# A change to a kernel

A Trainium2 kernel in Tile. Each change is traced through the code before it is run; then its result is given, and at the end why.

## The inputs

From the reference program:

~~~python
D_MODEL = 1024
BATCH = 1
SEQ = 256
DEPTH = 2
DEC_BATCH = 8
DEC_SEQ = 4
PAST_LEN = 2048
PAGE_SIZE = 128
N_MIXERS = 2
N_GDN_LAYERS = (DEPTH + 1) // 2
N_SSM_LAYERS = DEPTH // 2
CONV_WIDTH = 4
EPS = 1e-6
GDN_QK_HEADS = 8
GDN_V_HEADS = 16
GDN_HEAD_DIM = 128
GDN_QK_DIM = GDN_QK_HEADS * GDN_HEAD_DIM
GDN_V_DIM = GDN_V_HEADS * GDN_HEAD_DIM
GDN_CONV_DIM = 2 * GDN_QK_DIM + GDN_V_DIM
GDN_PROJ = GDN_CONV_DIM + GDN_V_DIM + 2 * GDN_V_HEADS
GDN_CHUNK = 64
SSM_D_INNER = 2 * D_MODEL
SSM_HEAD_DIM = 64
SSM_HEADS = SSM_D_INNER // SSM_HEAD_DIM
SSM_GROUPS = 4
SSM_STATE = 128
SSM_CONV_DIM = SSM_D_INNER + 2 * SSM_GROUPS * SSM_STATE
SSM_PROJ = SSM_D_INNER + SSM_CONV_DIM + SSM_HEADS
SSM_CHUNK = 64
FFN_HIDDEN = ((-(-8 * D_MODEL // 3) + 255) // 256) * 256
kernel_name = "hybrid_gdn_ssd_adaln_decode_step"
~~~

The reference program's inputs, by name, type and shape:

~~~text
x_prompt: float32 [1, 256, 1024]
x_sample: float32 [8, 4, 1024]
c_prompt: float32 [1, 1024]
c_sample: float32 [8, 1024]
state_gdn: float32 [1, 8, 16, 128, 128]
state_gdn_conv: float32 [1, 8, 3, 4096]
state_ssm: float32 [1, 8, 32, 64, 128]
state_ssm_conv: float32 [1, 8, 3, 3072]
w_mod: float32 [2, 1024, 6144]
b_mod: float32 [2, 6144]
norm_mix: float32 [2, 1024]
norm_ffn: float32 [2, 1024]
norm_final: float32 [1024]
gdn_w_in: float32 [1, 1024, 6176]
gdn_conv_w: float32 [1, 4, 4096]
gdn_a_log: float32 [1, 16]
gdn_dt_bias: float32 [1, 16]
gdn_norm: float32 [1, 128]
gdn_w_out: float32 [1, 2048, 1024]
ssm_w_in: float32 [1, 1024, 5152]
ssm_conv_w: float32 [1, 4, 3072]
ssm_conv_b: float32 [1, 3072]
ssm_a_log: float32 [1, 32]
ssm_dt_bias: float32 [1, 32]
ssm_d: float32 [1, 32]
ssm_norm: float32 [1, 2048]
ssm_w_out: float32 [1, 2048, 1024]
ffn_w_gate_up: float32 [2, 1024, 5632]
ffn_w_down: float32 [2, 2816, 1024]
~~~

## The kernel

This version passes the check below. Parts that the changes do not touch are left out, as marked.

~~~python
from contextlib import ExitStack, contextmanager
import concourse.bass as bass
import concourse.tile as tile
from concourse import mybir
from concourse._compat import with_exitstack
F32 = mybir.dt.float32
F32R = mybir.dt.float32r
I32 = mybir.dt.int32
AF = mybir.ActivationFunctionType
ALU = mybir.AluOpType
ADD, SUB, MUL, MIN, MAX = ALU.add, ALU.subtract, ALU.mult, ALU.min, ALU.max
P = 128
NP_ = 256
NS = 32
NT = NP_ + NS
NB = 8
DM = 1024
KD = DM // P
# ... lines 19 to 22 left out
def tile_hybrid_step(ctx: ExitStack, tc: tile.TileContext, I, O):
# ... lines 24 to 26 left out
    wp = ctx.enter_context(tc.tile_pool(name="wp", bufs=1))
    psd = ctx.enter_context(tc.tile_pool(name="psd", bufs=3, space=bass.MemoryType.PSUM))
    psm = ctx.enter_context(tc.tile_pool(name="psm", bufs=2, space=bass.MemoryType.PSUM))
    half = []
    pss = ctx.enter_context(tc.tile_pool(name="pss", bufs=1, space=bass.MemoryType.PSUM))
    dram = ctx.enter_context(tc.tile_pool(name="dram", bufs=1, space=bass.MemoryType.DRAM))
    def pm(shape, name, tag="f"):
        if tag == "m" and half:
            if len(half) == 1:
                half.append(psm.tile([P, 512], F32, tag="m", name=name))
                t = half[1][:, 0:256]
            else:
                t = half.pop()[:, 256:512]
# ... lines 40 to 50 left out
    def mm(out, lhsT, rhs, start=True, stop=True):
        return T.matmul(out, lhsT=lhsT, rhs=rhs, start=start, stop=stop)
    def burst(calls):
        first = calls[0]()
        with tc.issue_after(first.ins), tc.high_priority(offset=4000):
# ... lines 56 to 65 left out
            return S.activation(out=out, in_=a, func=f, bias=bias, scale=scale)
        else:
            return S.activation(out=out, in_=a, func=f, bias=bias, scale=scale, accum_out=accum)
    def cp(out, a):
        S.activation(out=out, in_=a, func=AF.Copy)
    ident = const.tile([P, P], F32, name="ident")
    ones = const.tile([P, P], F32, name="ones")
    triU = const.tile([P, P], F32, name="triU")
    mKQ = const.tile([P, 2, P], F32, name="mKQ")
    mS = const.tile([P, 2, P], F32, name="mS")
    lstS = const.tile([P, P], F32, name="lstS")
    strict32 = const.tile([P, 32], F32, name="strict32")
    eps = const.tile([P, 1], F32, name="eps")
    def sel(ap, pattern, base, cm, op=ALU.is_ge, fill=0.0):
        G.affine_select(out=ap, in_=ap, pattern=pattern, compare_op=op, fill=fill, base=base,
                        channel_multiplier=cm)
    G.memset(ident, 0.0)
    sel(ident, [[-1, P]], 0, 1, ALU.not_equal, 1.0)
    csT = const.tile([P, KD, 32], F32, name="csT")
    G.memset(csT, 0.0)
    G.memset(ones, 1.0)
    G.memset(eps, EPS)
    G.memset(triU, 1.0)
    sel(triU, [[1, P]], 0, -1)
    G.memset(mKQ, 1.0)
    sel(mKQ[:, 1, :], [[1, P]], 0, -1)
    sel(mKQ[:, 0, :].rearrange("p (b i) -> p b i", i=32), [[32, 4], [0, 32]], -1, -1)
    G.memset(mS, 1.0)
    G.memset(lstS, 1.0)
    for m, b0, c0, c1 in ((mS[:, 0, :], -1, 1, -1), (mS[:, 1, :], 0, 1, -1), (lstS[:, :], -1, -1, 1)):
        mv = m.rearrange("p (b t) -> p b t", t=4)
        sel(m, [[c0, P]], b0, c1)
        sel(mv, [[-4, 32], [0, 4]], 0, 1)
        sel(mv, [[4, 32], [0, 4]], 3, -1)
    lastS = const.tile([P, P], F32, name="lastS")
    G.memset(lastS, 1.0)
    sel(lastS, [[0, P]], -127, 1)
    G.memset(strict32, 1.0)
    for b in range(4):
        sel(strict32[32 * b:32 * b + 32], [[1, 32]], -1, -1)
    x = const.tile([P, KD, NT], F32, name="x")
    hh = const.tile([P, KD, NT], F32R, name="hh")
    hl = const.tile([P, KD, NT], F32R, name="hl")
    vT = [const.tile([P, P], F32, name=f"vT{i}") for i in range(4)]
    bmodT = vT[0][:, 0:96].rearrange("p (l s k) -> p l s k", l=2, s=6)
    nmix = lambda l: vT[0][:, 96 + 8 * l:104 + 8 * l]
    nffn = lambda l: vT[0][:, 112 + 8 * l:120 + 8 * l]
    nfin = vT[2][:, 120:128]
    cwg = vT[1].rearrange("p (w r) -> p w r", w=4)
    cws = vT[2][:, 0:120].rearrange("p (w r) -> p w r", w=5)
    nwssm = vT[3][:, 0:16]
    nwg = vT[3][:, 16:17]
    def raw_tile(name):
# ... lines 119 to 129 stand in the diff
                burst([lambda q=q, k=k, r=r_: mm(pmod[32 * q:32 * q + 32, :], csT[:, k, :], r[:, 256 * q:256 * q + 256],
# ... lines 131 to 137 stand in the diff
        pt = pm([P, 2, P], "pt")
        for h in range(2):
            T.transpose(pt[:, h, :], mt[:, h * P:(h + 1) * P], ident)
        tt(m.rearrange("p (q h) r -> p h q r", h=2),
           pt.rearrange("p h (q r) -> p h q r", q=4)[:, :, :, 0:9],
           bmodT[:, l, s, :].rearrange("p (q h) -> p h q", h=2).unsqueeze(3).to_broadcast([P, 2, 4, 9]), ADD)
        if s in (1, 4):
            nw = nmix(l) if s == 1 else nffn(l)
            stt(m, m, 1.0, nw.unsqueeze(2).to_broadcast([P, KD, 9]), ADD, MUL)
        yield
    mod = {(l, s): const.tile([P, KD, 9], F32, name=f"modT{l}{s}") for l in range(2) for s in range(6)}
    todo = []
    def queue_mods(l, ss_):
        for s in ss_:
            todo.append(mod_steps(l, s, mod[l, s]))
    done = [0]
    def fill(n=1):
        while n > 0 and todo:
            try:
                next(todo[0])
                n -= 1
                done[0] += 1
            except StopIteration:
                todo.pop(0)
    def ensure(rounds):
        fill(8 * rounds - done[0])
    neaS = const.tile([P, 32], F32, name="neaS")
    lnw = const.tile([P, 1], F32, name="lnw")
    class Norm:
        def add(self, k):
            if k == 0:
                self.acc = wp.tile([P, NT], F32, tag="acc", name="acc", bufs=1)
                act(self.acc, x[:, k, :], AF.Square)
                return
            sq = sqt("sq")
            act(sq, x[:, k, :], AF.Square)
            if k < KD - 1:
                tt(self.acc, self.acc, sq, ADD)
                if k == 3:
                    act(lnw, self.acc[:, 0:1], AF.Ln, bias=eps)
                return
            self.ss = pm([P, NT], "ss", "f" if half else "m")
            mm(self.ss, ones, self.acc, stop=False)
            self.mm = mm(self.ss, ones, sq, start=False)
        def rstd(self):
            r = wp.tile([P, NT], F32, tag="rs", name="rs", bufs=1)
            act(r, self.ss, AF.Ln, bias=eps, scale=1.0 / DM)
            act(r, r, AF.Exp, scale=-0.5)
            return r
        def apply(self, A, B, u=None, W=None, c0=0, at=()):
            r = None if u is not None else self.rstd()
            t = sqt("hs")[:, 0:256].rearrange("p (k t) -> p k t", k=KD)
            t4 = t.rearrange("p k (b t) -> p k b t", t=4)
            xs = (x if u is None else u)[:, :, NP_:NT].rearrange("p k (b t) -> p k b t", t=4)
            bc = lambda a: a[:, :, 1:9].unsqueeze(3).to_broadcast([P, KD, NB, 4])
            tt(t4, xs, bc(A), MUL)
            if u is None:
                tt(t, t, r[:, NP_:NT].unsqueeze(1).to_broadcast([P, KD, NS]), MUL)
            tt(t4, t4, bc(B), ADD)
            cp(hh[:, :, NP_:NT], t)
            tt(hl[:, :, NP_:NT], t, hh[:, :, NP_:NT].bitcast(F32), SUB)
            for k in range(KD):
                for i, a_ in enumerate(at):
                    if a_ == k:
                        load_early(W, c0, 4 * i, 4)
                if u is None:
                    v = sqt("hu")[:, 0:NP_]
                    stt(v, x[:, k, 0:NP_], A[:, k, 0:1], r[:, 0:NP_], MUL, MUL)
                    h = act(hh[:, k, 0:NP_], v, AF.Identity, bias=B[:, k, 0:1])
                    last = stt(hl[:, k, 0:NP_], v, B[:, k, 0:1], hh[:, k, 0:NP_].bitcast(F32), ADD, SUB)
                else:
                    v = u[:, k, 0:NP_]
                    ts(v, v, A[:, k, 0:1], B[:, k, 0:1], MUL, ADD)
                    cp(hh[:, k, 0:NP_], v)
                    tt(hl[:, k, 0:NP_], v, hh[:, k, 0:NP_].bitcast(F32), SUB)
            if u is None:
                self.after = [h, last]
        @contextmanager
        def behind(self):
            with tc.issue_after(self.after[0].ins), tc.issue_after(self.after[1].ins), \
                    tc.issue_after(self.mm.ins):
# ... lines 219 to 225 left out
    def chunk_load(W, c0, k0, nk, off=100):
        r = raw_tile("rw")
        n = nk * 256
        SY.dma_start(r[:, :n].rearrange("p (k c) -> p k c", c=256),
                     W[k0 * P:(k0 + nk) * P, c0:c0 + 256].rearrange("(k p) c -> p k c", p=P))
# ... lines 231 to 236 left out
    early = {}
    def load_early(W, c0, k0, nk):
        early[c0, k0] = chunk_load(W, c0, k0, nk, 0)
    def dense_chunk(ps, W, c0, k0, nk, kr, xh, xl):
        wh, wl = early.pop((c0, k0), None) or chunk_load(W, c0, k0, nk)
        for m in range(2):
            for k in range(nk):
                o = k * 256 + m * P
                kk = k0 + k
# ... lines 246 to 249 left out
    def dense_g(ps, W, c0, nK, xh, xl):
        ps.extend(psd.tile([P, NT], F32, tag="d", name="pd") for _ in range(2))
        for k0 in range(0, nK, 4):
            yield from dense_chunk(ps, W, c0, k0, min(4, nK - k0), (0, nK), xh, xl)
# ... lines 254 to 289 left out
    def mods(n):
        for _ in range(n):
            fill(1)
# ... lines 293 to 296 left out
    def plan(text, kinds):
        gens, n = [], 0
        for w in text.split():
            make, steps = kinds[w[0]]
            gens.append(make(int(w[1:])))
            n += steps or int(w[1:])
        return chain_gens(*gens), n
    def load32(W, c0):
        r = raw_tile("rw32")
        rv = r[:, :KD * 32].rearrange("p (k c) -> p k c", c=32)
        SY.dma_start(rv, W[:, c0:c0 + 32].rearrange("(k p) c -> p k c", p=P))
        wh = wp.tile([P, 1024], F32R, tag="wh", name="wh32", bufs=4)
        wl = wp.tile([P, 1024], F32R, tag="wl", name="wl32", bufs=2)
        G.memset(wh.bitcast(F32), 0.0)
        G.memset(wl.bitcast(F32), 0.0)
        whv = wh.rearrange("p (k c) -> p k c", c=P)
        wlv = wl.rearrange("p (k c) -> p k c", c=P)
        cp(whv[:, :, 0:32], rv)
        tt(wlv[:, :, 0:32], rv, whv[:, :, 0:32].bitcast(F32), SUB)
        return whv, wlv
    def dense32(W, c0, xh, xl):
        ps = psd.tile([P, NT], F32, tag="d", name="pd")
        whv, wlv = early.pop((c0, 32), None) or load32(W, c0)
        for k in range(KD):
            mm(ps, whv[:, k, :], xh[:, k, :], start=(k == 0), stop=False)
            mm(ps, wlv[:, k, :], xh[:, k, :], start=False, stop=False)
            mm(ps, whv[:, k, :], xl[:, k, :], start=False, stop=(k == KD - 1))
# ... lines 324 to 431 left out
    def out_proj(W, parts, nK, xh, xl, gt, nrm):
        for k0s in parts:
            ks = range(k0s[0], k0s[1], 4)
            wide = 2 if k0s[1] < nK and len(parts) == 2 and k0s[1] == 12 else 1
            for p0 in range(0, 4, wide):
# ... lines 437 to 440 left out
                for k0 in ks:
                    for p_ in pairs:
                        for m, _ in enumerate(dense_chunk(ps[p_], W, 256 * p_, k0, min(4, k0s[1] - k0), k0s, xh, xl)):
                            if k0 == ks[-1]:
                                with tc.high_priority(offset=100 if nrm is final[0] else 0):
                                    residual(2 * p_ + m, ps[p_][m], gt)
                                if k0s[1] == nK:
                                    nrm.add(2 * p_ + m)
                            yield
    def gdn(gt1, nrm):
        W = I["gdn_w_in"][0]
        gst = ExitStack()
        half.append(0)
        gp = gst.enter_context(tc.tile_pool(name="gp", bufs=1))
        sp = gst.enter_context(tc.tile_pool(name="gsp", bufs=2))
# ... lines 456 to 459 left out
        S.dma_start(dtb, I["gdn_dt_bias"][0].partition_broadcast(P))
        S.dma_start(nea, I["gdn_a_log"][0].partition_broadcast(P))
        S.dma_start(neaS, I["ssm_a_log"][0].partition_broadcast(P))
# ... lines 463 to 562 left out
        cv = Conv(sp, cwg, I["state_gdn_conv"][0], 32, O[3][0, 0], O[7][0], False)
# ... lines 564 to 566 left out
        def z_pair(j):
            r, q = j // 4, j % 4
            ps = []
            yield from dense_g(ps, W, 4096 + j * 256, KD, hh, hl)
# ... lines 571 to 575 left out
        def q_pair(p_):
            ps = []
            yield from dense_g(ps, W, p_ * 256, KD, hh, hl)
# ... lines 579 to 589 left out
        def v_pair(j):
            r, q = j // 4, j % 4
            ps = []
            yield from dense_g(ps, W, 2048 + j * 256, KD, hh, hl)
            vf = []
            for e in range(2):
                vf.append(sp.tile([P, 256], F32, tag="kf", name="vf"))
# ... lines 597 to 605 left out
        def s0_products(r, km):
# ... lines 607 to 614 left out
            for b in range(NB):
                s0 = raw_tile("s0")
                SY.dma_start(s0.rearrange("p (h v) -> p h v", h=8),
                             I["state_gdn"][0, b, 8 * r:8 * r + 8].rearrange("h k v -> k h v"))
# ... lines 619 to 624 left out
        with tc.tile_pool(name="gp1", bufs=1) as p1:
# ... lines 626 to 636 left out
            with tc.issue_after(eD.ins):
# ... lines 638 to 641 left out
            def k_pair(p_):
                ps = []
                yield from dense_g(ps, W, 1024 + p_ * 256, KD, hh, hl)
                kf = []
                for m in range(2):
                    j = 2 * p_ + m
                    kf.append(sp.tile([P, 256], F32, tag="kf", name="kf"))
# ... lines 649 to 660 left out
            w1, n1 = plan("k0 q0 k1 k3 q1 k2 q2 q3", dict(k=(k_pair, 7), q=(q_pair, 5), z=(z_pair, 5), v=(v_pair, 7)))
# ... lines 662 to 782 left out
        def scan(j):
            vt, zs = vts.pop(j), zss.pop(j)
            PP, U, Kd = pres.pop(j)
# ... lines 786 to 889 left out
            tt(epA[:, r], t2, p, SUB)
            po = apply_n([cb[:, e, :] for e in range(2)], epA[:, r])
            yield
            tt(qo, po, qo, ADD)
            oss = p2.tile([P, 2], F32, tag="soss", name="soss")
            for e in range(2):
                act(junk, qo[:, e, :], AF.Square, accum=oss[:, e:e + 1])
            ts(oss, oss, rq2[:, 16 + r:17 + r], 1.0 / P, MUL, MUL)
            ts(oss, oss, EPS, None, ADD)
            rr = p2.tile([P, 2], F32, tag="srr", name="srr")
            newton_rsqrt(p2, rr, oss, 2, "n2")
            ts(rr, rr, rq[:, 16 + r:17 + r], None, MUL)
            pO = pm([P, 2, P], "spO")
            for e in range(2):
                ts(qo[:, e, :], qo[:, e, :], rr[:, e:e + 1], None, MUL)
                T.transpose(pO[:, e, :], qo[:, e, :], ident)
            yield
            zv = zsm[:, r].rearrange("p e q t -> p (e q t)")
            stt(zv, pO.rearrange("p e t -> p (e t)"), nwg, zv, MUL, MUL)
            yield
        def sample_out(r, qs):
            for q in qs:
                oh, ol = ogt[4 * r + q]
                og = zsm[:, r, :, q, :]
                cp(oh[:, :, NP_:NT], og)
                tt(ol[:, :, NP_:NT], og, oh[:, :, NP_:NT].bitcast(F32), SUB)
            yield
        def seq(*g):
            return chain_gens(*g)
        class OV:
            def __init__(self, i):
                self.i = i
            def __getitem__(self, k):
                return ogt[k[1] // 2][self.i][:, k[1] % 2, :]
        proj = out_proj(I["gdn_w_out"][0], ((0, 8), (8, 16)), 16, OV(0), OV(1), gt1, nrm)
        run = lambda g: [None for _ in g]
        run(pre(0))
        fk = dict(v=(v_pair, 7), z=(z_pair, 5), m=(mods, 0), s=(sample, 9), p=(lambda n: take(proj, n), 0),
                  o=(lambda n: sample_out(n // 100, range(n // 10 % 10, n % 10)), 1))
        for j, (line, more) in enumerate((
                ("v2 m4 v3", 3),
                ("v4 m1 m3 z4", 6),
                ("m4 s0 v5", -2),
                ("m2 z5 v6", -1),
                ("v7 z6 m1 o004", 1),
                ("z7 p4 m1 s1", 0),
                ("m4 p5", 3),
                ("p1 o102 m3 p6 m1 o123", -1))):
            fl, n = plan(line, fk)
            weave((scan(j), 14), (pre(j + 1) if j < 7 else None, 13), (fl, n + more))
        run(sample_out(1, range(3, 4)))
        ensure(3)
# ... lines 942 to 947 stand in the diff
        ah = fp.tile([P, KF, NT], F32R, name="ah")
        al = fp.tile([P, KF, NT], F32R, name="al")
        W, WD = I["ffn_w_gate_up"][l], I["ffn_w_down"][l]
        def main():
            for p_ in range(KF // 2):
                pg, pu, gs = [], [], []
                yield from dense_g(pg, W, p_ * 256, KD, hh, hl)
                for m in range(2):
                    t = fp.tile([P, NT], F32, tag="gs", name="gs", bufs=4)
                    act(t, pg[m], AF.Silu)
                    gs.append(t)
                yield from dense_g(pu, W, FFN + p_ * 256, KD, hh, hl)
                for m in range(2):
                    k = 2 * p_ + m
                    t = gs[m]
                    tt(t, t, pu[m], MUL)
                    cp(ah[:, k, :], t)
                    tt(al[:, k, :], t, ah[:, k, :].bitcast(F32), SUB)
            yield from out_proj(WD, ((0, KF),), KF, ah, al, gt2, nrm)
        work = late(fst)
        with prev.behind():
            next(work)
# ... lines 970 to 975 stand in the diff
    def pattern(lp, src, outs, coefs, n, nm, vw=None):
        t = late_tile(lp, nm)
        h_ = t[:, 0:n]
        cp(h_, src)
        vw = vw or (lambda a: a)
        for i, (o, (c_, m_)) in enumerate(zip(outs, coefs)):
# ... lines 982 to 989 stand in the diff
            sel(selB[:, q, :].rearrange("p (b s t) -> p b s t", s=4, t=4), [[-4, NB], [0, 4], [-1, 4]], -32 * q, 1,
                ALU.not_equal, 1.0)
        kB = late_tile(lp, "kB").bitcast(F32).rearrange("p (j x) -> p j x", j=8)
        for r in range(2):
            G.tensor_copy(kB[:, 4 * r:4 * r + 4, :].rearrange("p j (b s t) -> p (j b) s t", s=4, t=4),
                          kqs[:, r, 0].rearrange("p q (b t) -> p (q b) t", t=4).unsqueeze(2).to_broadcast([P, 32, 4, 4]))
        KB = [lp.tile([P, 8 * P], F32R, name=f"KB{v}") for v in range(2)]
        for h2 in range(2):
            pk = pm([P, 4, P], "lk")
            for i in range(4):
                T.transpose(pk[:, i, :], kB[:, 4 * h2 + i, :], ident)
            pattern(lp, pk.rearrange("p a b -> p (a b)"), [KB[v][:, 512 * h2:512 * h2 + 512] for v in range(2)],
                    [(cK[:, v:v + 1], mK[:, v:v + 1]) for v in range(2)], 512, "lk")
        ddA = late_tile(lp, "ddA")[:, 0:512].bitcast(F32).rearrange("p (i x) -> p i x", i=4)
        for i in range(4):
            ts(ddA[:, i, :], epA[:, i // 2, i % 2, :], bteA[:, i:i + 1], None, MUL)
        DB = lp.tile([P, 2, 4, 256], F32R, name="DB")
        for q in range(4):
            pd = pm([P, 512], "ld")
            mm(pd, selB[:, q, :], ddA.rearrange("p a b -> p (a b)"))
            pattern(lp, pd, [DB[:, :, q, :]], [(cD, pat[:, 1:2])], 512, "ld",
                    lambda a: a.rearrange("p (r y) -> p r y", r=2))
        yield
        for b in range(NB):
            bq, v = b // 2, b % 2
            s = slice(32 * bq, 32 * bq + 32)
            for r in range(2):
                s0 = late_tile(lp, "s0u").bitcast(F32)
                s0v = s0.rearrange("p (h v) -> p h v", h=8)
                SY.dma_start(s0v, I["state_gdn"][0, b, 8 * r:8 * r + 8].rearrange("h k v -> k h v"))
                for q2 in range(2):
                    pu = pm([P, 4, P], "lu")
                    for i in range(2):
                        q = 2 * q2 + i
                        mm(pu[:, 2 * i:2 * i + 2, :].rearrange("p e v -> p (e v)"),
                           KB[v][s, (4 * r + q) * P:(4 * r + q + 1) * P], DB[s, r, q, :])
                    for i in range(4):
                        h = 4 * q2 + i
                        stt(s0v[:, h, :], s0v[:, h, :], elS[:, 2 * r + h % 2, h // 2, b:b + 1], pu[:, i, :], MUL, ADD)
                    yield
                SY.dma_start(O[6][0, b, 8 * r:8 * r + 8].rearrange("h k v -> k h v"), s0v)
    def ssm(gt1, nrm):
        W = I["ssm_w_in"][0]
        gst = ExitStack()
        gp = gst.enter_context(tc.tile_pool(name="sp0", bufs=1))
        yh = gp.tile([P, 16, NT], F32R, name="yh")
        yl = gp.tile([P, 16, NT], F32R, name="yl")
        dtb = gp.tile([P, 32], F32, name="sdtb")
        SY.dma_start(dtb, I["ssm_dt_bias"][0].partition_broadcast(P))
        Dp = gp.tile([P, 16], F32, name="Dp")
        Dr = gp.tile([P, 32], F32, name="Dr")
        SY.dma_start(Dr, I["ssm_d"][0].partition_broadcast(P))
# ... lines 1042 to 1056 left out
        sp = gst.enter_context(tc.tile_pool(name="sp1", bufs=2))
# ... lines 1058 to 1060 left out
        f2 = lambda a: a.rearrange("p a b -> p (a b)")
        f3 = lambda a: a.rearrange("p a b c -> p (a b c)")
        def decays():
            pdt = dense32(W, 5120, hh, hl)
            room = [sp.tile([P, 2, 384], F32, tag="sD", name="dec", bufs=3).rearrange("p e t -> p (e t)")
                    for _ in range(2)]
# ... lines 1067 to 1069 left out
                def tile(shape, dtype=F32, tag=None, name=None):
                    i = 0 if at_[0] + shape[1] <= 768 else 1
                    o = at_[i]
                    at_[i] += shape[1]
                    return room[i][0:shape[0], o:o + shape[1]]
# ... lines 1075 to 1085 left out
            softplus(Carve, f2(dt), 128, "ss")
# ... lines 1087 to 1121 left out
            mm(f2(plast), lastS, f2(cum))
# ... lines 1123 to 1139 left out
        cv = Conv(sp, cws, I["state_ssm_conv"][0], 24, O[5][0, 0], O[9][0], True)
        def bc_pair(p_):
            ps = []
            yield from dense_g(ps, W, 4096 + p_ * 256, KD, hh, hl)
# ... lines 1144 to 1156 left out
        def x_pair(g, h2):
            if h2 == 0:
                xfs[g] = sp.tile([P, 4, NP_], F32, tag="xf", name="xf")
                xts[g] = sp.tile([P, 2, 4, P], F32, tag="xt", name="xt")
            xf, xt = xfs[g], xts[g]
            ps = []
            yield from dense_g(ps, W, 2048 + (4 * g + 2 * h2) * P, KD, hh, hl)
            for m in range(2):
                pp = 2 * h2 + m
                at = cv.block(ps[m], 4 * g + pp)
                cv.silu(at, xf[:, pp, :], xsA[:, pp, g, :])
                yield
            px = pm([P, 2, 2, P], "pxt")
            for m in range(2):
                for c in range(2):
                    T.transpose(px[:, c, m, :], xf[:, 2 * h2 + m, c * P:(c + 1) * P], ident)
            hs_ = 8 * g + 4 * h2
            for c in range(2):
                tt(xt[:, c, 2 * h2:2 * h2 + 2, :].rearrange("p k (e y) -> p (k e) y", e=2),
# ... lines 1176 to 1178 left out
        def z_pair(g, h2):
            ps = []
            yield from dense_g(ps, W, (4 * g + 2 * h2) * P, KD, hh, hl)
# ... lines 1182 to 1188 left out
                D = sp.tile([P, 2, 384], F32, tag="sD", name="D", bufs=3)
# ... lines 1190 to 1199 left out
        def core(g, pt="m"):
            xf, xt = xfs.pop(g), xts.pop(g)
            CBm = epA.rearrange("p r e t -> p (r e) t")[:, 0:3, :]
            pcb = pm([P, 3, P], "pcb", pt)
            mm(f2(pcb[:, 0:2, :]), BC[:, g, 0:P], BC[:, 4 + g, :])
# ... lines 1205 to 1208 left out
            for pp in range(4):
                D = Ds.pop((g, pp))
                tt(D, D, f2(CBm).unsqueeze(1).to_broadcast([P, 2, 384]), MUL)
                py = pm([P, NP_], "py", pt)
                for e in range(2):
                    s = slice(64 * e, 64 * e + 64)
                    mm(py[s, :], xt[:, 0, pp, s], D[:, e, 0:256], stop=False)
                for e in range(2):
                    s = slice(64 * e, 64 * e + 64)
                    mm(py[s, P:], xt[:, 1, pp, s], D[:, e, 256:384], start=False)
                yield
                blk = 4 * g + pp
                stt(xf[:, pp, :], xf[:, pp, :], Dp[:, blk:blk + 1], py, MUL, ADD)
                tt(xf[:, pp, :], xf[:, pp, :], zfs[g, pp // 2][:, pp % 2, :], MUL)
                if pp == 0:
                    sq = sp.tile([P, NP_], F32, tag="sqa", name="sqa", bufs=1)
                    act(sq, xf[:, pp, :], AF.Square)
                else:
                    s1 = sqt("ssq")[:, 0:NP_]
                    act(s1, xf[:, pp, :], AF.Square)
# ... lines 1229 to 1233 left out
            xv = xt.rearrange("p c k (e y) -> p c (k e) y", e=2)
# ... lines 1235 to 1238 left out
            for pp in range(4):
                for c in range(2):
                    mm(pst[:, pp, :], xt[:, c, pp, :], Bt[:, c, g, :], start=(c == 0), stop=(c == 1))
# ... lines 1242 to 1245 left out
            for pp in range(4):
                blk = 4 * g + pp
                stt(xf[:, pp, :], xf[:, pp, :], nwssm[:, blk:blk + 1], r, MUL, MUL)
                cp(yh[:, blk, 0:NP_], xf[:, pp, :])
                tt(yl[:, blk, 0:NP_], xf[:, pp, :], yh[:, blk, 0:NP_].bitcast(F32), SUB)
                yield
        pyo = []
        def s0_products():
            kms = sp.tile([P, 1024], F32, tag="skms", name="skms", bufs=1)
            G.memset(kms, 0.0)
            masked_blocks(kms, BCs[:, 1])
            pyo.append(pss.tile([P, 512], F32, tag="s", name="pyo"))
            for b in range(NB):
                hs = []
                for h2 in range(2):
                    h0 = raw_tile("h0")
                    SY.dma_start(h0.rearrange("p (k n) -> p k n", k=8),
                                 I["state_ssm"][0, b, 16 * h2:16 * h2 + 16].rearrange("(k e) p n -> (e p) k n", e=2))
                    for gi in range(2):
# ... lines 1265 to 1269 left out
                        cp(h0[:, s], f2(pt))
                        hs.append(h0[:, s])
# ... lines 1272 to 1277 left out
        def sample_decays():
            cbs = sp.tile([P, 1024], F32, tag="skms", name="scbs", bufs=1).rearrange("p (i t) -> p i t", i=8)
            scb_.append(cbs)
            SY.dma_start(cbs, cumsd[:].partition_broadcast(P))
            yield
            for i in range(8):
                ts(cbs[:, i, :], cbs[:, i, :], cumA[:, i:i + 1], 0.0, SUB, MIN)
            act(cbs, cbs, AF.Exp)
            yield
        def sample():
            cbs = scb_[0]
            pcb = pm([P, P], "apcb")
            mm(pcb, f2(BCs[:, 0]), f2(BCs[:, 1]))
            CBA = sp.tile([P, P], F32, tag="CBA", name="CBA", bufs=1)
            tt(CBA, pcb, mS[:, 1, :], MUL)
            for i in range(8):
                stt(cbs[:, i, :], cbs[:, i, :], dtA[:, i:i + 1], CBA, MUL, MUL)
            pxa = pm([P, 4, P], "pxa")
            for pp in range(4):
                T.transpose(pxa[:, pp, :], f2(xsA[:, pp]), ident)
            xtA = sp.tile([P, 512], F32, tag="hT", name="xtA")
            cp(xtA, f2(pxa))
            yield
            py = pm([P, 512], "apy")
            for i in range(8):
                mm(py[:, 64 * i:64 * i + 64], cbs[:, i, :], xtA[:, 64 * i:64 * i + 64])
            yield
            yA = sp.tile([P, 512], F32, tag="hT", name="yA")
            tt(yA.rearrange("p (h y) -> p h y", h=8), pyo[0].rearrange("p (h y) -> p h y", h=8),
               ecA.unsqueeze(2).to_broadcast([P, 8, 64]), MUL)
            tt(yA, yA, py, ADD)
            pyT = pm([P, 4, P], "pyT")
            for pp in range(4):
                T.transpose(pyT[:, pp, :], yA[:, pp * P:(pp + 1) * P], ident)
            yield
            y1 = sp.tile([P, 4, 4, NS], F32, tag="so", name="y1s", bufs=1)
            tt(y1, xsA, kg(Dp), MUL)
            tt(f3(y1), f3(y1), f2(pyT), ADD)
            yield
            tt(f3(y1), f3(y1), f3(zsA), MUL)
            sq = sp.tile([P, 4, P], F32, tag="hT", name="sqs")
            act(f2(sq), f3(y1), AF.Square)
            pn = pm([P, 512], "apn")
            for pp in range(4):
                mm(pn[:, 0:1], sq[:, pp, :], ones[:, 0:1], start=(pp == 0), stop=(pp == 3))
            yield
            r = group_rstd(pn, 1)
            tt(y1, y1, kg(nwssm), MUL)
            y1k = y1.rearrange("p k g t -> p k (g t)")
            tt(y1k, y1k, r.unsqueeze(1).to_broadcast([P, 4, P]), MUL)
            yv = lambda a: a[:, :, NP_:NT].rearrange("p (g k) t -> p k g t", k=4)
            cp(yv(yh), y1)
            tt(yv(yl), y1, yv(yh).bitcast(F32), SUB)
# ... lines 1331 to 1337 stand in the diff
        kinds = dict(x=(lambda n: x_pair(n // 10, n % 10), 7), z=(lambda n: z_pair(n // 10, n % 10), 5), m=(mods, 0),
                     s=(lambda n: take(s0, n), 0), D=(lambda n: sample_decays(), 2), S=(lambda n: take(smp_, n), 0),
                     p=(lambda n: take(proj, n), 0),
                     Z=(lambda n: mix(z_pair(n // 100, n // 10 % 10), 5, take(smp_, n % 10), n % 10), 9))
        for g, (line, more, side, smore, nc_, np_, tag) in enumerate((
                ("z01 z00 x00 x01", 3, "m8", 8, 0, 8, "m"),
# ... lines 1344 to 1350 stand in the diff
                  (prep(g) if g < 4 else None, np_), (side if m else None, m + smore))
# ... lines 1352 to 1357 stand in the diff
        bB = late_tile(lp, "bB")[:, 0:512].bitcast(F32).rearrange("p (j x) -> p j x", j=4)
        G.tensor_copy(bB.rearrange("p j (b s t) -> p (j b) s t", s=4, t=4),
                      BCs[:, 0].rearrange("p q (b t) -> p (q b) t", t=4).unsqueeze(2).to_broadcast([P, 32, 4, 4]))
        pk = pm([P, 4, P], "lb")
        for i in range(4):
            T.transpose(pk[:, i, :], bB[:, i, :], ident)
        BB = lp.tile([P, 4, 2, P], F32R, name="BB")
        pattern(lp, pk.rearrange("p a b -> p (a b)"), [BB[:, :, v, :] for v in range(2)],
                [(cK[:, v:v + 1], mK[:, v:v + 1]) for v in range(2)], 512, "lb",
                lambda a: a.rearrange("p (g n) -> p g n", g=4))
        XB = lp.tile([P, 4, 512], F32R, name="XB")
        for g in range(4):
            xt_ = late_tile(lp, "xB").bitcast(F32)
            xB = xt_[:, 0:512].rearrange("p (k x) -> p k x", k=4)
            for s_ in range(4):
                G.tensor_copy(xB.rearrange("p k (b s t) -> p k b s t", s=4, t=4)[:, :, :, s_, :],
                              xsA[:, :, g, :].rearrange("p k (b t) -> p k b t", t=4))
            px = pm([P, 8, 64], "lx")
            for k in range(4):
                T.transpose(px[:, 2 * k:2 * k + 2, :].rearrange("p a b -> p (a b)"), xB[:, k, :], ident)
            xw = xt_[:, 512:1024].rearrange("p (k y) -> p k y", k=8)
            tt(xw, px, dtwB[:, 8 * g:8 * g + 8].unsqueeze(2).to_broadcast([P, 8, 64]), MUL)
            pattern(lp, xw.rearrange("p a b -> p (a b)"), [XB[:, g, :]], [(cD, pat[:, 1:2])], 512, "lx")
        yield
        for bq in range(4):
            for h2 in range(2):
                hv, Bz = [], []
                for g in (2 * h2, 2 * h2 + 1):
                    t = lp.tile([P, 2 * P], F32R, tag="Bz", name="Bz", bufs=3)
                    act(t, BB[:, g].rearrange("p v n -> p (v n)").bitcast(F32), AF.Copy, scale=mB[:, bq:bq + 1])
                    Bz.append(t)
                for v in range(2):
                    t = late_tile(lp, "h0u").bitcast(F32).rearrange("p (k n) -> p k n", k=8)
                    SY.dma_start(t, I["state_ssm"][0, 2 * bq + v, 16 * h2:16 * h2 + 16].rearrange(
                        "(k e) p n -> (e p) k n", e=2))
                    hv.append(t)
                for k2 in range(4):
                    pu = pm([P, 2, 2, P], "lsu")
                    for i in range(2):
                        k = 2 * k2 + i
                        g, pp = 2 * h2 + k // 4, k % 4
                        mm(pu[:, i].rearrange("p v n -> p (v n)"), XB[:, g, pp * P:(pp + 1) * P], Bz[k // 4])
                    for i in range(2):
                        k = 2 * k2 + i
                        g, pp = 2 * h2 + k // 4, k % 4
                        for v in range(2):
                            o = 8 * g + 2 * bq + v
                            stt(hv[v][:, k, :], hv[v][:, k, :], elP[:, pp, o:o + 1], pu[:, i, v, :], MUL, ADD)
                    yield
                for v in range(2):
                    SY.dma_start(O[8][0, 2 * bq + v, 16 * h2:16 * h2 + 16].rearrange("(k e) p n -> (e p) k n", e=2), hv[v])
    queue_mods(0, (1, 0, 2, 3, 4, 5))
    queue_mods(1, range(6))
    nrm = Norm()
    with tc.tile_pool(name="boot", bufs=1) as bp:
        cin = bp.tile([9, DM], F32, name="cin")
        SY.dma_start(cin[0:1], I["c_prompt"])
        SY.dma_start(cin[1:9], I["c_sample"])
        act(cin, cin, AF.Silu)
        pc = pm([P, KD, 32], "pc")
        for k in range(KD):
            T.transpose(pc[:, k, 0:9], cin[:, k * P:(k + 1) * P], ident[:9, :9])
        cp(csT[:, :, 0:9], pc[:, :, 0:9])
        fill(2)
        vr = [bp.tile([P, P], F32, name=f"vr{i}") for i in range(4)]
        rw = lambda a: a.rearrange("(r c) -> r c", c=P)
        SY.dma_start(vr[0][0:96], I["b_mod"].rearrange("l (r c) -> (l r) c", c=P))
        SY.dma_start(vr[0][96:112], I["norm_mix"].rearrange("l (r c) -> (l r) c", c=P))
        SY.dma_start(vr[0][112:128], I["norm_ffn"].rearrange("l (r c) -> (l r) c", c=P))
        for i, n in enumerate((P, P, NS)):
            t = bp.tile([P, DM], F32, name=f"xt{i}")
            src = I["x_prompt"][0, i * P:(i + 1) * P, :] if i < 2 else I["x_sample"].rearrange("b t d -> (b t) d")
# ... lines 1430 to 1435 left out
            if i < 2:
                fill(2)
# ... lines 1438 to 1440 left out
        fill(4)
        for k in range(KD):
            nrm.add(k)
        r = nrm.rstd()
        xr = bp.tile([P, KD, NT], F32, name="xr")
        for k in range(KD):
            tt(xr[:, k, :], x[:, k, :], r, MUL)
        SY.dma_start(vr[1], I["gdn_conv_w"].rearrange("o w (r c) -> (o w r) c", c=P))
        SY.dma_start(vr[2][0:96], I["ssm_conv_w"].rearrange("o w (r c) -> (o w r) c", c=P))
        SY.dma_start(vr[2][96:120], I["ssm_conv_b"].rearrange("o (r c) -> (o r) c", c=P))
        SY.dma_start(vr[2][120:128], rw(I["norm_final"]))
        SY.dma_start(vr[3][0:16], I["ssm_norm"].rearrange("o (r c) -> (o r) c", c=P))
        SY.dma_start(vr[3][16:17], I["gdn_norm"])
        pv = pm([P, 4, P], "pv2")
        for i, n in ((1, P), (2, P), (3, 17)):
            T.transpose(pv[:, i, :n], vr[i][:n], ident[:n, :n])
            V.tensor_copy(vT[i][:, :n], pv[:, i, :n])
        for t in (vT[1], vT[2][:, 0:120], vT[3][:, 0:17]):
            ts(t, t, 0.5, None, MUL)
        ensure(2)
        early[6144, 32] = load32(I["gdn_w_in"][0], 6144)
        nrm.apply(mod[0, 1], mod[0, 0], xr, I["gdn_w_in"][0], 1024, ())
    gt1, sh2, sc2, gt2 = [mod[0, s] for s in (2, 3, 4, 5)]
    nrm = Norm()
    gdn(gt1, nrm)
    half.clear()
    nrm.apply(sc2, sh2, None, I["ffn_w_gate_up"][0], 0, (0,))
    c2 = ctx.enter_context(tc.tile_pool(name="const2", bufs=1))
    mB = c2.tile([P, 4], F32, name="mB")
    G.memset(mB, 0.0)
    for bq in range(4):
        G.memset(mB[32 * bq:32 * bq + 32, bq:bq + 1], 1.0)
    pat = c2.tile([P, 3], F32, name="pat")
    cK = c2.tile([P, 2], F32, name="cK")
    mK = c2.tile([P, 2], F32, name="mK")
    cD = c2.tile([P, 1], F32, name="cD")
    with tc.tile_pool(name="boot2", bufs=1) as bp:
        pr = bp.tile([P, 3, P], F32, name="pr")
        G.memset(pr, 0.0)
        for i, w in enumerate((8, 4, 16)):
            G.memset(pr[:, i, :].rearrange("p (a h w) -> p a h w", h=2, w=w)[:, :, 1, :], 1.0)
        pp_ = pm([P, 3, P], "ppat")
        for i in range(3):
            T.transpose(pp_[:, i, :], pr[:, i, :], ident)
        V.tensor_copy(pat, pp_[:, :, 0])
        mD = pat[:, 1:2]
        ts(cD, mD, -2.0, 1.0, MUL, ADD)
        pv2 = bp.tile([P, 2], F32, name="pv2")
        ts(pv2[:, 0:1], pat[:, 2:3], -1.0, 1.0, MUL, ADD)
        V.tensor_copy(pv2[:, 1:2], pat[:, 2:3])
        cl = bp.tile([P, 1], F32, name="cl")
        ts(cl, pat[:, 0:1], -2.0, 1.0, MUL, ADD)
        ts(cK, pv2, cl, None, MUL)
        ts(mK, pv2, pat[:, 0:1], None, MUL)
    xsA = c2.tile([P, 4, 4, NS], F32, name="xsA")
    dtwB = c2.tile([P, 32], F32, name="dtwB")
    elP = c2.tile([P, 4, 32], F32, name="elP")
    BCs = c2.tile([P, 2, 4, NS], F32, name="BCs")
    mods1 = [mod[1, s] for s in range(6)]
# ... lines 1500 to 1511 stand in the diff
            self.w = fin.tile([P, DM], F32, name="nfb")
            SY.dma_start(self.w, I["norm_final"].partition_broadcast(P))
            self.y = [fin.tile([P, DM], F32, name=f"y{i}") for i in range(3)]
            self.ss = fin.tile([P, 3, 6], F32, name="fss")
            G.memset(self.ss, 1.0)
            G.memset(self.ss[:, :, 5], EPS)
        def add(self, k):
            if k % 2 == 0 and k < 6:
                return
            k0, c = (k - 1, k // 2) if k < 6 else (k, k - 3)
            w = (k + 1 - k0) * P
            for i, n in enumerate((P, P, NS)):
                p_ = pm([P, 256], "fa", "m" if i == 2 else "f")
                for m in range(k + 1 - k0):
                    T.transpose(p_[:n, m * P:(m + 1) * P], x[:, k0 + m, i * P:i * P + n], ident)
                act(sqt("fjunk")[:n, 0:w], p_[:n, 0:w], AF.Square, scale=DM ** -0.5, accum=self.ss[:n, i, c:c + 1])
                tt(self.y[i][:n, k0 * P:k0 * P + w], p_[:n, 0:w], self.w[:n, k0 * P:k0 * P + w], MUL)
        def finish(self):
            a = fin.tile([P, 3], F32, name="fa")
            r = fin.tile([P, 3], F32, name="fr")
            V.tensor_reduce(out=a, in_=self.ss, op=ADD, axis=mybir.AxisListType.X)
            newton_rsqrt(fin, r, a, 3, "nf")
            for i, n in enumerate((P, P, NS)):
                dst = O[0][0, i * P:(i + 1) * P, :] if i < 2 else O[1].rearrange("b t d -> (b t) d")
                for h, s in enumerate((slice(0, 512), slice(512, DM)) if i < 2 else (slice(0, DM),)):
                    y = self.y[i][:n, s]
                    if h == 1:
                        act(y, y, AF.Copy, scale=r[:n, i:i + 1])
                    else:
                        ts(y, y, r[:n, i:i + 1], None, MUL)
# ... lines 1542 to 1548 stand in the diff
        'gdn_norm', 'gdn_w_out', 'ssm_w_in', 'ssm_conv_w', 'ssm_conv_b', 'ssm_a_log', 'ssm_dt_bias', 'ssm_d',
        'ssm_norm', 'ssm_w_out', 'ffn_w_gate_up', 'ffn_w_down']
_OUTS = [(1, 256, 1024), (8, 4, 1024), (1, 1, 16, 128, 128), (1, 1, 3, 4096), (1, 1, 32, 64, 128), (1, 1, 3, 3072),
         (1, 8, 16, 128, 128), (1, 8, 3, 4096), (1, 8, 32, 64, 128), (1, 8, 3, 3072)]
def kernel(**inputs):
    import numpy as _np
    import concourse.bacc as _bacc
    import concourse.tile as _tile
    from concourse import mybir as _mybir
    from concourse.bass_utils import run_bass_kernel_spmd as _run
    nc = _bacc.Bacc("TRN2", target_bir_lowering=False, num_devices=1)
    arrays, I, O = {}, {}, []
    for name in _INS:
        a = _np.ascontiguousarray(inputs[name])
        arrays[f"in_{name}_dram"] = a
        I[name] = nc.dram_tensor(f"in_{name}_dram", a.shape, _mybir.dt.from_np(a.dtype), kind="ExternalInput").ap()
    for i, shape in enumerate(_OUTS):
        O.append(nc.dram_tensor(f"out_{i}_dram", shape, _mybir.dt.float32, kind="ExternalOutput").ap())
    with _tile.TileContext(nc) as tc:
        tile_hybrid_step(tc, I, O)
    r = _run(nc, [arrays], core_ids=[0])
    return tuple(r.results[0][f"out_{i}_dram"] for i in range(len(_OUTS)))
~~~

## The check

Each version is built for the chip and then run in the instruction-level simulator with its race detector on. The run must end, and the outputs must be finite and agree with the reference within bounds. A version can fail by a data race, a semaphore race, a deadlock, NaN or inf, wrong values, a read of memory that it has not written, or a refusal by the build. The simulator fills memory that was never written with NaN and refuses most reads of bytes that still belong to an earlier tile. Tile gives a tile its slot at its first write; tiles of one tag take their slots in the order in which the code first writes them, while other ready work may be reordered; a deadlock over slots is found when the kernel is built.

## Change 1, to the kernel above

~~~diff
--- before.py
+++ after.py
@@ -119,11 +119,12 @@
         return wp.tile([P, 1024], F32, tag="raw", name=name, bufs=6)
     def sqt(name):
         return wp.tile([P, NT], F32, tag="sq", name=name, bufs=3)
+    spare = []
     def mod_steps(l, s, m):
         pmod = pss.tile([P, 256], F32, tag="s", name=f"mod{l}{s}")
         rs_ = []
         for k in range(KD):
-            r = raw_tile(f"wm{l}{s}{k}")
+            r = spare.pop(0)() if spare else raw_tile(f"wm{l}{s}{k}")
             SY.dma_start(r, I["w_mod"][l, k * P:(k + 1) * P, s * DM:(s + 1) * DM])
             rs_.append(r)
             if k % 2:
@@ -131,7 +132,7 @@
                                                  start=(k == 1), stop=(k == KD - 2))
                        for k, r_ in ((k, rs_[1]), (k - 1, rs_[0])) for q in range(4)])
                 rs_.clear()
-            if k < KD - 1:
+            if k:
                 yield
         mt = sqt("mt")[:, 0:256]
         cp(mt, pmod)
@@ -942,6 +943,11 @@
         run(proj)
         ensure(6)
         gst.close()
+    def hold(nrm, tiles):
+        spare.extend(tiles)
+        fill(3)
+        with tc.issue_after(nrm.mm.ins):
+            fill(4)
     def ffn(l, gt2, prev, nrm, late, n_late, n_mods):
         fst = ExitStack()
         fp = fst.enter_context(tc.tile_pool(name=f"ffn{l}", bufs=1))
@@ -970,6 +976,11 @@
         fill(n_mods[0])
         n_mods[1] = n_mods[1] if l == 0 else 96 - done[0]
         weave((main(), 136), (work, n_late), (mods(n_mods[1]), n_mods[1] + n_mods[2]) if n_mods[1] > 0 else (None, 0))
+        if l == 0:
+            ensure(8)
+            early[5120, 32] = load32(I["ssm_w_in"][0], 5120)
+            load_early(I["ssm_w_in"][0], 4096, 0, 4)
+            hold(nrm, [lambda: late_tile(lps[0], "wms").bitcast(F32)] * 4)
         fst.close()
     def late_tile(lp, name):
         return lp.tile([P, 1024], F32R, tag="st", name=name, bufs=4)
@@ -982,8 +993,10 @@
             u = (late_tile(lp, nm + "u")[:, 0:n] if i else t[:, n:2 * n]).bitcast(F32)
             act(u, src, AF.Copy, scale=m_)
             stt(o, vw(h_.bitcast(F32)), c_, vw(u), MUL, ADD)
+    lps = []
     def late_gdn(fst):
         lp = fst.enter_context(tc.tile_pool(name="lateg", bufs=1))
+        lps.append(lp)
         selB = lp.tile([P, 4, P], F32, name="selB")
         G.memset(selB, 0.0)
         for q in range(4):
@@ -1331,7 +1344,7 @@
             yield
         s0 = s0_products()
         seq = chain_gens
-        fill(4)
+        fill(1)
         weave((decays(), 6), (seq(*[bc_pair(p_) for p_ in range(4)]), 29), (mods(4), 18))
         smp_ = sample()
         proj = out_proj(I["ssm_w_out"][0], ((0, 12), (12, 16)), 16, yh, yl, gt1, nrm)
@@ -1344,7 +1357,7 @@
                 ("z11 x10 x11 z10", 5, "s28", 2, 13, 23, "f"),
                 ("x20 x21 z21 z20", 0, "s13 D2", 4, 16, 7, "m"),
                 ("x30 x31 Z304 z31 S9", 0, "", 0, 17, 9, "m"),
-                ("p24", 0, "m8", 12, 15, 0, "f"))):
+                ("p24", 0, "m4", 12, 15, 0, "f"))):
             main, n = plan(line, kinds)
             side, m = plan(side, kinds)
             weave((core(g - 1, tag) if g else None, nc_), (main, n + more),
@@ -1352,6 +1365,11 @@
         for _ in proj:
             pass
         ensure(11)
+        for k0 in (0, 4):
+            load_early(I["ffn_w_gate_up"][1], 0, k0, 4)
+        flat = lambda t: t.rearrange("p a b c -> p (a b c)")
+        hold(nrm, [lambda: f2(sp.tile([P, 4, NP_], F32, tag="xf", name="wmx"))] * 2 +
+             [lambda: flat(sp.tile([P, 2, 4, P], F32, tag="xt", name="wmt"))] * 2)
         gst.close()
     def late_ssm(fst):
         lp = fst.enter_context(tc.tile_pool(name="lates", bufs=1))
@@ -1500,12 +1518,10 @@
     prev, nrm = nrm, Norm()
     ffn(0, gt2, prev, nrm, late_gdn, 36, [6, 10, 9])
     sh1, sc1, gt1, sh2, sc2, gt2 = mods1
-    ensure(8)
-    early[5120, 32] = load32(I["ssm_w_in"][0], 5120)
-    nrm.apply(sc1, sh1, None, I["ssm_w_in"][0], 4096, (0,))
+    nrm.apply(sc1, sh1)
     nrm = Norm()
     ssm(gt1, nrm)
-    nrm.apply(sc2, sh2, None, I["ffn_w_gate_up"][1], 0, (4,))
+    nrm.apply(sc2, sh2)
     fin = ctx.enter_context(tc.tile_pool(name="fin", bufs=1))
     class Final:
         def __init__(self):
@@ -1542,7 +1558,7 @@
                     SY.dma_start(dst[:, s], y)
     prev, nrm = nrm, Final()
     final[0] = nrm
-    ffn(1, gt2, prev, nrm, late_ssm, 36, [6, 0, 9])
+    ffn(1, gt2, prev, nrm, late_ssm, 36, [0, 0, 9])
     nrm.finish()
 _INS = ['x_prompt', 'x_sample', 'c_prompt', 'c_sample', 'state_gdn', 'state_gdn_conv', 'state_ssm', 'state_ssm_conv',
         'w_mod', 'b_mod', 'norm_mix', 'norm_ffn', 'norm_final', 'gdn_w_in', 'gdn_conv_w', 'gdn_a_log', 'gdn_dt_bias',
~~~

### Trace

1. Diff, hunk by hunk.
 - `mod_steps`: the eight weight tiles of a round may come from a `spare` list instead of tag `raw` (6 bufs). The yield moves from `if k < KD - 1` to `if k`.
 - New `hold(nrm, tiles)`: fills `spare`, then `fill(3)`, then `fill(4)` behind `nrm.mm`.
 - `ffn`, l == 0: `ensure(8)`, `load32`, `load_early` and `hold` now come before `fst.close()`, with four tiles of tag `st` from the late pool.
 - `lps` records that pool.
 - `ssm`: `fill(4)` becomes `fill(1)`, and the last `m8` becomes `m4`. At the end come two early loads and a `hold` with two `xf` and two `xt` tiles.
 - The two `nrm.apply` calls lose their loads, and `ffn(1)` gets `[0, 0, 9]`.

2. Yields per round. Before: k = 0..6 gives seven, and the closing `yield` makes eight. After: k = 1..7 gives seven, plus the closing one, eight again. So `ensure(rounds)` with `8 * rounds` still counts rounds. Step 1 of a round now covers k = 0 and 1, steps 2 to 7 cover k = 2..7, and step 8 is the tail that reads `pmod` by `cp(mt, pmod)`. The counts agree.

3. The spare tiles. `fill(3)` from a round boundary covers k = 0, 1, 2, 3: exactly four `spare.pop(0)()` calls, so the list empties. `late_tile` is `[P, 1024]` F32R, bitcast to F32. `xf` is 4*256 = 1024 elements and `xt` 2*4*128 = 1024, flattened by `f2` and `flat` to [P, 1024]. `r[:, 256 * q:256 * q + 256]` for q = 0..3 fits. The bursts for k = 1 and k = 3 are emitted inside `fill(3)`, so every reader of a spare tile precedes `fst.close()` or `gst.close()` in the code. These close.

4. Names. `lps` is assigned in the enclosing function before `ffn` is called, and `late_gdn` appends at its first `next(work)`. `nrm.mm` is set by `add` at k = 7, which `out_proj` reaches at its end. In `ssm`, `f2` is defined and `nrm` is the parameter. `apply` with `W=None, at=()` never calls `load_early`. These close.

5. Early loads. Keys `(5120, 32)` and `(4096, 0)` are popped by `dense32` and by the first `bc_pair`; keys `(0, 0)` and `(0, 4)` by the first `dense_g(pg, W, 0, ...)`. `chunk_load`'s buffer counts are in left-out lines; `load32` shows `wl` with 2 bufs, and the two chunks held for `ffn(1)` are consumed first and in order. No cycle is visible there.

6. The accumulator slot. `pmod = pss.tile([P, 256], F32, tag="s", ...)` and `pyo.append(pss.tile([P, 512], F32, tag="s", name="pyo"))` share tag `s` in pool `pss`, which has `bufs=1`. Question: is a round open when `pyo` is first written? A round owns the slot from its first burst until `cp(mt, pmod)` in step 8, so `pyo` finds no round open when `done` is a multiple of 8.

7. The counter by hand in the old code. `gdn` ends with `ensure(6)`, giving 48. `ffn(0)` adds `fill(6)` and `mods(10)`: 64, and `ensure(8)` adds nothing. `ssm`: `fill(4)` 68, `mods(4)` 72, row g = 0 with `m8` 80. Row g = 1 then runs `s28`, the `s0_products` steps: 80 is a boundary. Rows 2 and 3 hold no `m`, and row 4's `m8` gives 88, which is what `ensure(11)` expects. Every constant agrees.

8. The counter in the new code. At `hold` in `ffn(0)`: 64 + 3 + 4 = 71. `fill(1)` gives 72, closing that round. `mods(4)` gives 76. Row g = 0 is unchanged, `("z01 z00 x00 x01", 3, "m8", ...)`: 84. Row g = 1 then starts `s28` with `done` = 84 = 8*10 + 4. Round 11 (l = 1, s = 4) stands after step 4: k = 0..4 loaded, bursts for k = 1 and 3 issued, bursts for 5 and 7 and the tail not yet. Only row 4's `m4`, now 88, emits them. If `done` entering `ffn(0)` exceeded 48 by some unseen amount, the new count would still be 4 off the old one.

9. Can reordering free the slot? `pyo`'s first write needs the slot, so it waits for `cp(mt, pmod)`. That needs the bursts of k = 5 and 7, whose weights come from `raw_tile("wm14...")`, as `spare` is empty. Those tiles have tag `raw` with 6 slots and are first written after the tag's earlier tiles. Those include the `h0` tiles of `s0_products`: 8 values of b times two halves, 16 tiles. The printed lines put `h0[:, s]` into `hs` for the batch's products; the consuming matmul is in left-out lines, but `pyo` is what `sample` later reads as those products. `h0` slots therefore come free only after matmuls into `pyo`. With 6 slots, the 16 `h0` tiles cannot pass, and the later dense weights (`rw`) of the same tag queue behind them too.

10. The cycle: `pyo` write waits for `pmod` release; `pmod` release waits for the k = 5 weight tile; that tile waits behind the `h0` tiles; these wait for products into `pyo`. No engine choice or priority opens it, since both tags are taken in code order.

11. Remaining places. The second `hold`, if reached, goes 88 to 95; `n_mods[1]` becomes 96 - 95 = 1, and `mods(1)` emits the tail of `mod[1, 5]` early in the weave, before `gt2` is read by `residual`. That closes.

12. Weighing. Spare tiles, names and the early loads hold up. The broken round boundary at `pyo` is met on every schedule, while slots are assigned. The expected result is a deadlock over slots, reported at the build.

Verdict before the run: it deadlocks (chance of passing: 5 in 100).

### Result

The version deadlocked.

~~~text
DeadlockException: Deadlock detected!
Tile scbs_10245 (needed by I-10246, InstDMACopy from kernel.py::1294) is waiting for a slot of tag 'skms' of pool 'sp1' (bufs=1); all of that tag's slots are held by skms_9184.
Tile rw_9480 (needed by I-9481, InstDMACopy from kernel.py::230) is waiting for a slot of tag 'raw' of pool 'wp' (bufs=6); all of that tag's slots are held by h0_9189, h0_9245, h0_9318, h0_9374, h0_9446, wm144_8961.
Tile pyo_9188 (needed by I-9289, InstMatmult from kernel.py::52) is waiting for a slot of tag 's' of pool 'pss' (bufs=1); all of that tag's slots are held by mod14_8858.
Tile D_9846 (needed by I-9847, InstDMACopy from kernel.py::1204) is waiting for a slot of tag 'sD' of pool 'sp1' (bufs=3); all of that tag's slots are held by D_9147, D_9369, D_9467.
If the tiles on a line above must be live at the same time, raise bufs= for their tag or give some of them another tag.
  line 1583, in kernel: with _tile.TileContext(nc) as tc:
~~~

## Trying a fix

Step 8 found it: pyo_9188 waits on mod14_8858, the round left open at 84. As steps 9 and 10 say, h0_9189 and its successors block rw_9480's tag. Row 0 must end at 80, so the four dropped steps belong there, not in row 4.

~~~diff
--- before.py
+++ after.py
@@ -1354,9 +1354,9 @@
                      Z=(lambda n: mix(z_pair(n // 100, n // 10 % 10), 5, take(smp_, n % 10), n % 10), 9))
         for g, (line, more, side, smore, nc_, np_, tag) in enumerate((
-                ("z01 z00 x00 x01", 3, "m8", 8, 0, 8, "m"),
+                ("z01 z00 x00 x01", 3, "m4", 8, 0, 8, "m"),
                 ("z11 x10 x11 z10", 5, "s28", 2, 13, 23, "f"),
                 ("x20 x21 z21 z20", 0, "s13 D2", 4, 16, 7, "m"),
                 ("x30 x31 Z304 z31 S9", 0, "", 0, 17, 9, "m"),
-                ("p24", 0, "m4", 12, 15, 0, "f"))):
+                ("p24", 0, "m8", 12, 15, 0, "f"))):
             main, n = plan(line, kinds)
             side, m = plan(side, kinds)
~~~

The counter now runs 71, 72, 76, 80 before s28, so mod14 is not open when pyo is first written; row 4 carries it from 80 to 88, as in the passing kernel. The second hold reaches 95 and leaves one step. Remaining risks are the spare tiles and the two early chunks, whose buffer counts are partly in left-out lines. The printed lines show no further cycle. Chance of passing: 88 in 100.

The patched version passed the check.

The run confirms that with row 0 ending at 80 the build and the check pass, spare tiles and early loads included; the patched version was not run on a chip. The patch cures the fault: four modulation steps leave row 0, and row 4 regains its four. It adds no dependency by hand and keeps both `hold` calls. Row 0 is not the one possible place: dropping `mods(4)` would also bring `done` to 80 there, but was not run. The two edits were tested together.

## Why change 1 failed

The rule that decides the case: a modulation round that is open keeps the one slot of tag `s` in pool `pss` until its tail, `cp(mt, pmod)`. If the weight loads that the tail still needs stand behind the `h0` tiles in tag `raw`, neither `pyo` nor the tail can go on. A `done` that is a multiple of 8 when `s28` starts rules this out; change 1 made it 84. It comes from the shared tag, from `bufs=1` and from the message. Before the change the steps of `fill(4)`, `mods(4)` and row 0's `m8` added up to whole rounds at that point; no statement there enforced it.

On a chip. The build stops while the instructions are being ordered, so no program exists and nothing reaches a chip.

The trace in hindsight. The forecast before the first run was right, and steps 6, 8 and 10 decided it and hold. Step 9 rested on left-out lines for the claim that `h0` is released only after products into `pyo`; the message fits that but does not print the reader. Step 5 rested on left-out buffer counts of `chunk_load`; the patched version keeps those early loads and passes, so that doubt is settled for the check.

To carry over. When a change moves steps of a generator between `fill` calls, recount `done` up to each other user of the accumulator's single slot, and check that no round that has written its accumulator still needs tiles that queue behind that user's tiles. A multiple of the round's length is the simple safe count.
